# A change to a kernel

A Trainium2 kernel in Tile. Each change is traced through the code before it is run; then its result is given, and at the end why.

## The reference

~~~python
import math
import jax, jax.numpy as jnp
from jax import lax
import numpy as np
D_MODEL = 1024
BATCH = 1
SEQ = 1024
DEPTH = 1
EPS = 1e-6
Q_BLOCK = 128
H_A = 8
QK_NOPE = 128
QK_ROPE = 64
V_DIM = 128
Q_LORA = 256
KV_LORA = 128
ROPE_THETA = 10000.0
H_B = 16
KV_B = 4
GROUP = H_B // KV_B
HD_B = 64
WINDOW = 128
NUM_BUCKETS = 32
MAX_DISTANCE = 128
D_FF = 2816
CONV_W = 3
W_IN_SIZES = (Q_LORA, KV_LORA + QK_ROPE, H_B * HD_B, KV_B * HD_B, KV_B * HD_B, D_MODEL, D_MODEL)
W_IN_COLS = sum(W_IN_SIZES)
W_IN_SPLITS = tuple(int(s) for s in np.cumsum(W_IN_SIZES)[:-1])
kernel_name = "hybrid_mla_swa_gated_convffn_encoder"
def rms_norm(x, g):
    xf = x.astype(jnp.float32)
    y = xf * lax.rsqrt(jnp.mean(xf * xf, axis=-1, keepdims=True) + EPS)
    return (y * g.astype(jnp.float32)).astype(x.dtype)
def apply_rope(x, positions):
    half = QK_ROPE // 2
    inv_freq = ROPE_THETA ** (-jnp.arange(half, dtype=jnp.float32) / half)
    ang = positions.astype(jnp.float32)[:, None] * inv_freq[None, :]
    cos = jnp.cos(ang)[None, :, None, :]
    sin = jnp.sin(ang)[None, :, None, :]
    xf = x.astype(jnp.float32)
    x1, x2 = xf[..., :half], xf[..., half:]
    out = jnp.concatenate([x1 * cos - x2 * sin, x2 * cos + x1 * sin], axis=-1)
    return out.astype(x.dtype)
def t5_bucket(rel):
    nb = NUM_BUCKETS // 2
    max_exact = nb // 2
    base = (rel > 0).astype(jnp.int32) * nb
    n = jnp.abs(rel)
    nf = jnp.maximum(n, 1).astype(jnp.float32)
    large = max_exact + (jnp.log(nf / max_exact) / math.log(MAX_DISTANCE / max_exact)
                         * (nb - max_exact)).astype(jnp.int32)
    large = jnp.minimum(large, nb - 1)
    return base + jnp.where(n < max_exact, n, large)
def mla_branch(q_lat, kv_lat, positions, q_a_norm_g, w_q_b, kv_a_norm_g, w_kv_b):
    B, S, _ = q_lat.shape
    q = (rms_norm(q_lat, q_a_norm_g) @ w_q_b).reshape(B, S, H_A, QK_NOPE + QK_ROPE)
    q = jnp.concatenate([q[..., :QK_NOPE], apply_rope(q[..., QK_NOPE:], positions)], axis=-1)
    c_kv, k_rope = kv_lat[..., :KV_LORA], kv_lat[..., KV_LORA:]
    kv = (rms_norm(c_kv, kv_a_norm_g) @ w_kv_b).reshape(B, S, H_A, QK_NOPE + V_DIM)
    k_nope, v = kv[..., :QK_NOPE], kv[..., QK_NOPE:]
    k_rope = apply_rope(k_rope[:, :, None, :], positions)
    k = jnp.concatenate([k_nope, jnp.broadcast_to(k_rope, (B, S, H_A, QK_ROPE))], axis=-1)
    scale = 1.0 / math.sqrt(QK_NOPE + QK_ROPE)
    nblk = S // Q_BLOCK
    qb = q.reshape(B, nblk, Q_BLOCK, H_A, QK_NOPE + QK_ROPE).transpose(1, 0, 2, 3, 4)
    def attend(q_blk):
        s = jnp.einsum('bqhd,bkhd->bhqk', q_blk, k, preferred_element_type=jnp.float32) * scale
        p = jax.nn.softmax(s, axis=-1).astype(v.dtype)
        return jnp.einsum('bhqk,bkhd->bqhd', p, v)
    o = lax.map(attend, qb)
    return o.transpose(1, 0, 2, 3, 4).reshape(B, S, H_A * V_DIM)
def window_branch(q, k, v, rel_bias, sinks):
    B, S, _ = q.shape
    q = q.reshape(B, S, KV_B, GROUP, HD_B)
    k = k.reshape(B, S, KV_B, HD_B)
    v = v.reshape(B, S, KV_B, HD_B)
    pad = ((0, 0), (WINDOW, WINDOW), (0, 0), (0, 0))
    kp = jnp.pad(k, pad)
    vp = jnp.pad(v, pad)
    span = Q_BLOCK + 2 * WINDOW
    a = jnp.arange(Q_BLOCK, dtype=jnp.int32)[:, None]
    c = jnp.arange(span, dtype=jnp.int32)[None, :]
    rel = c - WINDOW - a
    in_band = jnp.abs(rel) <= WINDOW
    bias = rel_bias[t5_bucket(rel)].astype(jnp.float32)
    bias = bias.transpose(2, 0, 1).reshape(KV_B, GROUP, Q_BLOCK, span)
    sink = sinks.astype(jnp.float32).reshape(1, KV_B, GROUP, 1, 1)
    scale = 1.0 / math.sqrt(HD_B)
    nblk = S // Q_BLOCK
    qb = q.reshape(B, nblk, Q_BLOCK, KV_B, GROUP, HD_B).transpose(1, 0, 2, 3, 4, 5)
    def attend(args):
        q_blk, n = args
        start = n * Q_BLOCK
        k_blk = lax.dynamic_slice_in_dim(kp, start, span, axis=1)
        v_blk = lax.dynamic_slice_in_dim(vp, start, span, axis=1)
        key_pos = start - WINDOW + c
        valid = in_band & (key_pos >= 0) & (key_pos < S)
        s = jnp.einsum('bqhgd,bkhd->bhgqk', q_blk, k_blk,
                       preferred_element_type=jnp.float32) * scale + bias
        s = jnp.where(valid, s, -1e30)
        sink_col = jnp.broadcast_to(sink, (B, KV_B, GROUP, Q_BLOCK, 1))
        p = jax.nn.softmax(jnp.concatenate([s, sink_col], axis=-1), axis=-1)[..., :span]
        return jnp.einsum('bhgqk,bkhd->bqhgd', p.astype(v_blk.dtype), v_blk)
    o = lax.map(attend, (qb, jnp.arange(nblk, dtype=jnp.int32)))
    return o.transpose(1, 0, 2, 3, 4, 5).reshape(B, S, H_B * HD_B)
def conv_ffn(h, w_up, conv_w, conv_b, w_down):
    u = h @ w_up
    up = jnp.pad(u, ((0, 0), (1, 1), (0, 0)))
    u = up[:, :-2] * conv_w[0] + up[:, 1:-1] * conv_w[1] + up[:, 2:] * conv_w[2] + conv_b
    g, val = u[..., :D_FF], u[..., D_FF:]
    return (jax.nn.silu(g) * val) @ w_down
def setup_inputs(seed: int = 0) -> dict:
    key = jax.random.key(seed)
    ks = jax.random.split(key, 20)
    f32 = jnp.float32
    L = DEPTH
    def nrm(k, shape, scale):
        return jax.random.normal(k, shape, f32) * scale
    def gain(k, shape):
        return 1.0 + 0.05 * jax.random.normal(k, shape, f32)
    return {
        "x": jax.random.normal(ks[0], (BATCH, SEQ, D_MODEL), f32),
        "positions": jnp.arange(SEQ, dtype=jnp.int32),
        "norm1_g": gain(ks[1], (L, D_MODEL)),
        "w_in": nrm(ks[2], (L, D_MODEL, W_IN_COLS), D_MODEL ** -0.5),
        "q_a_norm_g": gain(ks[3], (L, Q_LORA)),
        "w_q_b": nrm(ks[4], (L, Q_LORA, H_A * (QK_NOPE + QK_ROPE)), Q_LORA ** -0.5),
        "kv_a_norm_g": gain(ks[5], (L, KV_LORA)),
        "w_kv_b": nrm(ks[6], (L, KV_LORA, H_A * (QK_NOPE + V_DIM)), KV_LORA ** -0.5),
        "rel_bias": nrm(ks[7], (NUM_BUCKETS, H_B), 0.5),
        "sinks": nrm(ks[8], (L, H_B), 0.5),
        "w_out": nrm(ks[9], (L, D_MODEL, D_MODEL), D_MODEL ** -0.5),
        "norm2_g": gain(ks[10], (L, D_MODEL)),
        "w_up": nrm(ks[11], (L, D_MODEL, 2 * D_FF), D_MODEL ** -0.5),
        "conv_w": nrm(ks[12], (L, CONV_W, 2 * D_FF), CONV_W ** -0.5),
        "conv_b": nrm(ks[13], (L, 2 * D_FF), 0.02),
        "w_down": nrm(ks[14], (L, D_FF, D_MODEL), D_FF ** -0.5),
        "final_norm_g": gain(ks[15], (D_MODEL,)),
    }
def reference(x, positions, norm1_g, w_in, q_a_norm_g, w_q_b, kv_a_norm_g, w_kv_b, rel_bias,
              sinks, w_out, norm2_g, w_up, conv_w, conv_b, w_down, final_norm_g):
    for l in range(DEPTH):
        h = rms_norm(x, norm1_g[l])
        proj = h @ w_in[l]
        q_lat, kv_lat, q_b, k_b, v_b, gate_a, gate_b = jnp.split(proj, W_IN_SPLITS, axis=-1)
        o_a = mla_branch(q_lat, kv_lat, positions, q_a_norm_g[l], w_q_b[l],
                         kv_a_norm_g[l], w_kv_b[l])
        o_b = window_branch(q_b, k_b, v_b, rel_bias, sinks[l])
        mixed = jax.nn.sigmoid(gate_a) * o_a + jax.nn.sigmoid(gate_b) * o_b
        x = x + mixed @ w_out[l]
        x = x + conv_ffn(rms_norm(x, norm2_g[l]), w_up[l], conv_w[l], conv_b[l], w_down[l])
    return rms_norm(x, final_norm_g)
_drawn_inputs = setup_inputs
def setup_inputs(seed=0):
    import zlib
    import numpy as np
    out = dict(_drawn_inputs(seed))
    spreads = {}
    factors = {'norm1_g': 6.766,
     'q_a_norm_g': 8.0,
     'kv_a_norm_g': 8.0,
     'sinks': 8.0,
     'conv_b': 22.712,
     'norm2_g': 8.0}
    for name, (base, spread) in spreads.items():
        noise = np.random.default_rng([zlib.crc32(name.encode()), seed]).standard_normal(out[name].shape)
        drawn = base * np.exp(spread * noise) if base else spread * noise
        out[name] = __import__('jax').numpy.asarray(drawn.astype(out[name].dtype))
    for name, factor in factors.items():
        out[name] = (out[name] * factor).astype(out[name].dtype)
    return out
~~~

## The kernel

This version passes the check below. Parts that the changes do not touch are left out, as marked.

~~~python
import math
from contextlib import ExitStack
import numpy as np
import concourse.bass as bass
import concourse.tile as tile
from concourse import mybir
from concourse._compat import with_exitstack
from concourse.masks import make_identity
F32 = mybir.dt.float32
BF16 = mybir.dt.bfloat16
F32R = mybir.dt.float32r
I32 = mybir.dt.int32
# ... lines 13 to 15 left out
PSUM = bass.MemoryType.PSUM
P = 128
S = 1024
D = 1024
NT = S // P
KD = D // P
EPS = 1e-6
H_A = 8
NOPE = 128
# ... lines 25 to 32 left out
D_FF = 2816
NF = D_FF // P
SPAN = P + 2 * WINDOW
LAT = Q_LORA + KV_LORA + ROPE
# ... lines 37 to 40 left out
C_GB = C_GA + D
# ... lines 42 to 49 left out
MAGIC = 12582912.0
PI_IN = 3.1415925
def f32(ap):
    return ap.bitcast(F32)
@with_exitstack
def encoder_layer(ctx, tc, x, positions, norm1_g, w_in, q_a_norm_g, w_q_b, kv_a_norm_g, w_kv_b,
                  rel_bias, sinks, w_out, norm2_g, w_up, conv_w, conv_b, w_down, final_norm_g,
                  onehot, freq, out):
    nc = tc.nc
    x, w_in, w_q_b, w_kv_b = x[0], w_in[0], w_q_b[0], w_kv_b[0]
    w_out, w_up, conv_w, w_down, out = w_out[0], w_up[0], conv_w[0], w_down[0], out[0]
    cp = ctx.enter_context(tc.tile_pool(name="cp", bufs=1))
    wp = ctx.enter_context(tc.tile_pool(name="wp", bufs=1))
# ... lines 63 to 69 stand in the diff
    qr_d = [dp.tile([P, H_A, 512], F32, name=f"qr_d{j}") for j in range(2)]
    lat_d = dp.tile([NT, P, Q_LORA + KV_LORA], F32, name="lat_d")
    wqk_d = dp.tile([2, P, H_A, P], F32, name="wqk_d")
    wq_v = w_q_b.rearrange("(k p) (h c) -> p k h c", p=P, c=NOPE + ROPE)
    kv_w = w_kv_b.rearrange("p (h c) -> p h c", c=NOPE + VD)
    def weights(src, a, b, pool=None):
        raw = wp.tile([P, a, b], F32, tag="raw", bufs=2, name="raw")
        nc.sync.dma_start(raw, src)
        n = 4 if pool is None else 1
        hi = (pool or wp).tile([P, a, b], F32R, tag="whi", bufs=n, name="whi")
        lo = (pool or wp).tile([P, a, b], F32R, tag="wlo", bufs=n, name="wlo")
        nc.scalar.copy(hi, raw)
        nc.gpsimd.tensor_tensor(lo, raw, f32(hi), op=ALU.subtract)
        return hi, lo
    def weights4(src, a, b, c):
        raw = wp.tile([P, a, b, c], F32, tag="raw", bufs=2, name="raw")
        for i in range(a):
            nc.sync.dma_start(raw[:, i], src[:, i])
        hi = wp.tile([P, a, b, c], F32R, tag="whi", bufs=4, name="whi")
        lo = wp.tile([P, a, b, c], F32R, tag="wlo", bufs=4, name="wlo")
        nc.scalar.copy(hi, raw)
        nc.gpsimd.tensor_tensor(lo, raw, f32(hi), op=ALU.subtract)
        return hi, lo
    def columns(w, c0, n, pool=None):
        k = w.shape[0] // P
        return weights(w[:, c0:c0 + n].rearrange("(k p) c -> p k c", p=P), k, n, pool)
    def split(hi, lo, src):
        nc.scalar.copy(hi, src)
        nc.vector.tensor_tensor(lo, src, f32(hi), op=ALU.subtract)
    def three(ps, terms):
        n = len(terms)
        for i, (a, b) in enumerate(terms):
            nc.tensor.matmul(ps, a, b, start=(i == 0), stop=(i == n - 1))
# ... lines 103 to 114 left out
    def row(pool, src, n, name):
        t = pool.tile([P, n], F32, name=name)
        nc.sync.dma_start(t, bass.AP(src.tensor, src.offset, [[0, P], [1, n]]))
# ... lines 118 to 120 left out
    cosv = cp.tile([P, NT, hr], F32, name="cosv")
    sinv = cp.tile([P, NT, hr], F32, name="sinv")
    kr = cp.tile([P, NT, ROPE], F32, name="kr")
    c_kr = Q_LORA + KV_LORA
    def rope(dst, src, cs, sn, t1, t2):
        for lo_, sign in ((0, -1.0), (hr, 1.0)):
            a, b = src[..., lo_:lo_ + hr], src[..., hr - lo_:ROPE - lo_]
            nc.vector.tensor_tensor(t1[..., lo_:lo_ + hr], a, cs, op=ALU.mult)
            nc.vector.scalar_tensor_tensor(t2[..., lo_:lo_ + hr], b, sign, sn, op0=ALU.mult, op1=ALU.mult)
        nc.vector.tensor_tensor(dst, t1, t2, op=ALU.add)
# ... lines 131 to 135 left out
    for j in range(2):
        ht_h.append(big([P, KD, 512], f"ht_h{j}"))
        ht_l.append(big([P, KD, 512], f"ht_l{j}"))
    with ExitStack() as p0:
        rp = p0.enter_context(tc.tile_pool(name="rp", bufs=1))
        ps = p0.enter_context(tc.tile_pool(name="ps0", bufs=1, space=PSUM))
        xts = []
        n1row = rp.tile([P, D], F32, name="n1row")
        wl = []
        def load_x(i):
            xts.append(rp.tile([P, D], F32, tag="xt", bufs=4, name="xt"))
            nc.sync.dma_start(xts[i], x[i * P:(i + 1) * P, :])
        def load_wl(j):
            raw = rp.tile([P, 2, LAT], F32, tag="wraw", bufs=4, padded_shape=[P, 2, 512], name="wlraw")
            nc.sync.dma_start(raw, w_in[2 * P * j:2 * P * (j + 1), :LAT].rearrange("(k p) c -> p k c", p=P))
            hi = rp.tile([P, 2, LAT], F32R, name=f"wlhi{j}")
            lo = rp.tile([P, 2, LAT], F32R, name=f"wllo{j}")
            nc.vector.tensor_copy(hi, raw)
            eng = nc.vector if j % 2 else nc.gpsimd
            eng.tensor_tensor(lo, raw, f32(hi), op=ALU.subtract)
            wl.append((hi, lo))
        warm = ps.tile([P, 512], F32, tag="pj", bufs=4, name="warm")
        for _ in range(WARM):
# ... lines 159 to 161 left out
        load_x(0)
        nc.sync.dma_start(n1row, bass.AP(norm1_g.tensor, norm1_g.offset, [[0, P], [1, D]]))
        load_wl(0)
        load_wl(1)
        load_x(1)
        load_wl(2)
        load_wl(3)
        for i in range(2, 4):
            load_x(i)
        def normed(i):
            if i == len(xts):
                load_x(i)
            xt = xts[i]
            tok = slice(i * P, (i + 1) * P)
# ... lines 176 to 180 left out
            pt = ps.tile([P, KD, P], F32, tag="pt", bufs=2, name="pt")
            for k in range(KD):
                nc.tensor.transpose(pt[:, k, :], xt[:, k * P:(k + 1) * P], ident)
            hf, tok = i // 4, slice(i % 4 * P, (i % 4 + 1) * P)
# ... lines 185 to 208 left out
        def absorb_load():
            for src in (wq_v[:, 0, :, :NOPE], wq_v[:, 1, :, :NOPE], kv_w[:, :, :NOPE]):
                raw = rp.tile([P, H_A, NOPE], F32, tag="wraw", bufs=4, name="wqn")
# ... lines 212 to 227 left out
        for i in range(NT):
# ... lines 229 to 239 left out
            tok = slice(i % 4 * P, (i % 4 + 1) * P)
            pj = ps.tile([P, 512], F32, tag="pj", bufs=4, name="pj")
            terms = []
            for k in range(KD):
                wh, wlo = wl[k // 2][0][:, k % 2, :], wl[k // 2][1][:, k % 2, :]
# ... lines 245 to 285 left out
    with ExitStack() as pa:
        ap_ = pa.enter_context(tc.tile_pool(name="ap_", bufs=1, reuse_waits="tile"))
        ps = pa.enter_context(tc.tile_pool(name="psA", bufs=1, space=PSUM, reuse_waits="tile"))
        def project(w, hf, post):
            hi, lo = w()
            pj = ps.tile([P, 512], F32, tag="pj", bufs=3, name="pj")
            tok = slice(hf * 512, (hf + 1) * 512)
# ... lines 293 to 337 left out
        def gates(t, name, c0):
            w = once(c0 + t * P)
            def post(pj, tok):
                hf = tok.start // 512
# ... lines 342 to 351 left out
        def values():
            wv = [columns(w_in[4 * P * j:4 * P * (j + 1)], C_V, KV_B * HD_B) for j in range(2)]
            for i in range(NT):
                tok = slice(i % 4 * P, (i % 4 + 1) * P)
                pj = ps.tile([P, 512], F32, tag="pj", bufs=3, name="pv")
                pv = pj[:, :KV_B * HD_B]
                terms = []
                for k in range(KD):
                    wh, wlo = wv[k // 4][0][:, k % 4, :], wv[k // 4][1][:, k % 4, :]
# ... lines 361 to 365 left out
        def rotated():
            wr = weights4(wq_v[:, :, :, NOPE:], 2, H_A, ROPE)
            def turn(*srcs):
                pt = ps.tile([P, 512], F32, tag="sc", bufs=2, name="ptq")
# ... lines 370 to 389 left out
            def prep(i):
                tok = slice(i * P, (i + 1) * P)
# ... lines 392 to 403 left out
            for i in range(NT):
# ... lines 405 to 408 left out
                terms = []
# ... lines 410 to 443 left out
        def s1(t, n):
# ... lines 445 to 459 left out
            for j in range(2):
                sc = ps.tile([P, 512], F32, tag="sc", bufs=2, name="sc")
                three(sc[:, :w], [(qss[t][j][:, q0], kws[g][0][:, kc]), (qss[t][j][:, q0], kws[g][1][:, kc])])
                nc.vector.tensor_tensor_reduce(
                    out=st[:, j, SPAN - w:SPAN], in0=sc[:, :w], in1=bt[:, j, c0:c0 + w], scale=-1.0,
                    scalar=nsink[:, 2 * t + j:2 * t + j + 1], op0=ALU.add, op1=ALU.min,
# ... lines 466 to 472 left out
        def s2(t, n):
            st = sts.pop((t, n))
            _, nk = around(n)
            w = nk * P
            pt = ps.tile([P, 4, 2, P], F32, tag="pt", bufs=1, name="ptw")
            for c in range(nk):
                for j in range(2):
                    c0 = SPAN - w + c * P
                    nc.tensor.transpose(pt[:, c, j, :], st[:, j, c0:c0 + P], ident)
            pth = ap_.tile([P, 3, 2, P], F32R, tag="pth", bufs=2, name="pth")
            ptl = ap_.tile([P, 3, 2, P], F32R, tag="ptl", bufs=2, name="ptl")
            split(pth[:, :nk], ptl[:, :nk], pt[:, :nk])
            pts_[t, n] = pth, ptl
        def s3(t, n):
            pth, ptl = pts_.pop((t, n))
            lo_k, nk = around(n)
            g = t // 2
            hf, nn = n // 4, n % 4
            if nn == 0:
                obs[t, hf] = ap_.tile([P, 512], F32, tag="ob", bufs=3, name="ob")
            ob = obs[t, hf]
            q0 = slice(nn * P, (nn + 1) * P)
            po = ps.tile([P, 512], F32, tag="po", bufs=1, name="po")
            terms = []
            for c in range(nk):
                v = vw[:, lo_k + c, g, :]
                terms += [(v, pth[:, c]), (v, ptl[:, c])]
            pov = po[:, :2 * P].rearrange("p (j q) -> p j q", q=P)
            three(pov, terms)
            t2 = ap_.tile([HD_B, 2, P], F32, tag="t2", bufs=2, name="t2")
            nc.scalar.copy(t2, pov[HD_B:])
            for j in range(2):
                nc.vector.tensor_tensor(ob[j * HD_B:(j + 1) * HD_B, q0], pov[:HD_B, j], t2[:, j], op=ALU.add)
            if n == NT - 1:
                for hf in range(2):
                    ob = obs.pop((t, hf))
                    nc.vector.tensor_tensor(ob, ob, gts.pop((t, "b", hf)), op=ALU.mult)
                    nc.sync.dma_start(mb_d[t][:, hf * 512:(hf + 1) * 512], ob)
        def drain(gen):
            for _ in gen:
                pass
        rot = rotated()
        next(rot)
        for _ in values():
            next(rot, None)
# ... lines 518 to 524 left out
        def steps():
            for t in range(KD):
                gb, ga = gates(t, "b", C_GB), gates(t, "a", C_GA)
                if t < KD - 1:
                    q_ = queries(t + 1)
                    gens = [gb[0], gb[1], ga[0], q_[0], ga[1], q_[1]]
                    total = 24
                    if t % 4 == 3:
                        gens += keys((t + 1) // 2)
                        total = 32
                else:
                    gens = [gb[0], ga[0], gb[1], ga[1], dense_start()]
                    total = 20
                chain_ = (None for gen in gens for _ in gen)
                done, pos = 0, 0
                for n in range(NT):
                    for stage in range(3):
                        if stage == 0:
                            if n + 1 < NT:
                                s1(t, n + 1)
                            elif t + 1 < KD:
# ... lines 546 to 550 left out
                        elif t > 0:
                            s3(t - 1, NT - 1)
                        pos += 1
                        while done < math.ceil(total * pos / 24):
                            next(chain_, None)
                            done += 1
                    if n == NT - 1:
                        drain(chain_)
                    yield t, n
        todo = steps()
        with tc.manual_schedule(engines={mybir.EngineType.PE}):
            while next(todo) != (KD - 1, MANUAL):
                pass
        drain(todo)
# ... lines 565 to 573 stand in the diff
        lt_h, lt_l = lt["h"], lt["l"]
        scale = 1.0 / math.sqrt(NOPE + ROPE)
        wqk = {}
        qs = {}
        def absorbing(u):
            h = u % H_A
            return weights4(wqk_d.rearrange("k p h c -> p k h c")[:, :, h:h + 4, :], 2, 4, P)
        wqk[0] = absorbing(0)
        def absorbed(u, tag="pj"):
            h, hf = u % H_A, u // H_A
            qh, ql = qs[u] = [bp.tile([P, 512], F32R, tag="q", bufs=4, name="q") for _ in range(2)]
            tok = slice(hf * 512, (hf + 1) * 512)
            if tag == "pj":
                pj = ps.tile([P, 512], F32, tag="pj", bufs=1, name="pjq")
            else:
                pj = ps.tile([P, S], F32, tag="sc", bufs=2, name="pjs")[:, :512]
            terms = []
            for k in range(2):
                wh, wlo = [w[:, k, h % 4] for w in wqk[u // 4]]
                terms += [(wh, lt_h[:, k, tok]), (wh, lt_l[:, k, tok]), (wlo, lt_h[:, k, tok])]
            three(pj, terms)
            split(qh, ql, pj)
        pes = {}
        def scores(i):
# ... lines 598 to 600 left out
            q0 = slice(qt * P, (qt + 1) * P)
            sc = ps.tile([P, S], F32, tag="sc", bufs=2, name="sc")
            for kf in range(2):
                kc = slice(kf * 512, (kf + 1) * 512)
                three(sc[:, kc], [(qh[:, q0], lt_h[:, 2, kc]), (qh[:, q0], lt_l[:, 2, kc]), (ql[:, q0], lt_h[:, 2, kc]),
                                  (qr[:, h, q0], lt_h[:, 3, kc]), (qr[:, h, q0], lt_l[:, 3, kc])])
            nm = cp.tile([P, 1], F32, tag="nmb", bufs=4, name="nmb")
            nc.vector.tensor_reduce(nm, sc, axis=AX.X, op=ALU.max, negate=True)
# ... lines 609 to 611 left out
            pe = pes[i] = bp.tile([P, S], F32, tag="p", bufs=3, name="p")
            nc.scalar.activation(pe, sc, AF.Exp, bias=nms, scale=scale, accum_out=sm)
            ri = cp.tile([P, 1], F32, tag="rib", bufs=4, name="rib")
            nc.vector.reciprocal(ri, sm)
            nc.gpsimd.tensor_tensor(pe, pe, ri.broadcast_to([P, S]), op=ALU.mult)
        pT = {}
        def turned(i):
            u, qt = i // 4, i % 4
            pe = pes.pop(i)
            if qt == 0:
                pT[u] = [[bp.tile([P, 4, 512], F32R, tag="pT", bufs=4, name="pT") for _ in range(2)] for _ in range(2)]
            qq = slice(qt * P, (qt + 1) * P)
            for gk in range(2):
                pt = ps.tile([P, 4, P], F32, tag="pt", bufs=2, name="pt")
                for c in range(4):
                    kcol = (gk * 4 + c) * P
                    nc.tensor.transpose(pt[:, c, :], pe[:, kcol:kcol + P], ident)
                split(pT[u][0][gk][:, :, qq], pT[u][1][gk][:, :, qq], pt)
        ocs = {}
        def weighted(u):
            th, tl = pT.pop(u)
            po = ps.tile([P, 512], F32, tag="po", bufs=1, name="po")
            terms = []
            for gk in range(2):
                for c in range(4):
                    vh, vl = ct[0][:, gk * 4 + c, :], ct[1][:, gk * 4 + c, :]
                    terms += [(vh, th[gk][:, c, :]), (vh, tl[gk][:, c, :]), (vl, th[gk][:, c, :])]
            three(po, terms)
            oh_, ol_ = [bp.tile([P, 512], F32R, tag="oc", bufs=2, name="oc") for _ in range(2)]
            split(oh_, ol_, po)
            ocs[u] = oh_, ol_
        def mixed(u):
            h, hf = u % H_A, u // H_A
            tok = slice(hf * 512, (hf + 1) * 512)
            oh_, ol_ = ocs.pop(u)
            pj = ps.tile([P, 512], F32, tag="pj", bufs=1, name="pjo")
            wh, wlo = wv[0][:, h, :], wv[1][:, h, :]
            three(pj, [(wh, oh_), (wh, ol_), (wlo, oh_)])
            gat = bp.tile([P, 512], F32, tag="gat", bufs=1, name="gat")
            nc.sync.dma_start(gat, ga_d[h][:, tok])
# ... lines 652 to 662 stand in the diff
        cv = craw.rearrange("p (t c) -> p t c", c=KV_LORA)
        nc.sync.dma_start(cv, lat_d.rearrange("t p c -> p t c")[:, :, Q_LORA:])
        ct = [bp.tile([P, NT, KV_LORA], F32R, name=f"ct{j}") for j in range(2)]
        split(ct[0], ct[1], cv)
        wvr = wp.tile([P, H_A, VD], F32, tag="raw", bufs=2, name="wvr")
        nc.sync.dma_start(wvr, kv_w[:, :, NOPE:])
        wv = [bp.tile([P, H_A, VD], F32R, name=f"wv{j}") for j in range(2)]
        nc.scalar.copy(wv[0], wvr)
        nc.gpsimd.tensor_tensor(wv[1], wvr, f32(wv[0]), op=ALU.subtract)
        scores(1)
        ni = H_A * NT
        for i in range(ni):
            u, qt = i // 4, i % 4
            if i + 2 < ni:
                scores(i + 2)
            if qt == 0 and u > 0:
                weighted(u - 1)
            turned(i)
            if qt == 0 and u + 1 < ni // 4:
                absorbed(u + 1)
            if qt == 1 and u > 0:
# ... lines 684 to 703 stand in the diff
        ps = pc.enter_context(tc.tile_pool(name="psC", bufs=1, space=PSUM, reuse_waits="tile"))
        n2row = xp.tile([P, D], F32, name="n2row")
        cwr = cc.tile([2 * NF, 4, P], F32, name="cwr")
        for j in range(4):
            src = conv_w[j] if j < 3 else conv_b[0]
            nc.sync.dma_start(cwr[:, j], src.rearrange("(f p) -> f p", p=P))
        turns = {}
        def second(i, xt):
            hn = cc.tile([P, D], F32, tag="hn", bufs=2, name="hn")
            ss = cp.tile([P, 1], F32, tag="ss", bufs=4, name="ss2")
            nc.scalar.activation(hn, xt, AF.Square, accum_out=ss)
            r = rstd_of(cp, ss, D)
            nc.vector.scalar_tensor_tensor(hn, xt, r, n2row, op0=ALU.mult, op1=ALU.mult)
            pt = ps.tile([P, KD, P], F32, tag="pt", bufs=3, name="pt")
            for k in range(KD):
                nc.tensor.transpose(pt[:, k], hn[:, k * P:(k + 1) * P], ident)
            turns[i] = pt
            q = slice(i % 4 * P, (i % 4 + 1) * P)
            def put(c, src, eng):
                hi, lo = hs[c][:, 0, :, q], hs[c][:, 1, :, q]
                nc.scalar.copy(hi, src)
                sub(eng, lo, src, f32(hi))
            def part():
                return cc.tile([P, 4, P], F32, tag="tt", bufs=3, name="tt")
            if i < 4:
                put(B11, pt[:, :4], nc.vector)
                put(B21, pt[:, 4:], nc.vector)
                return
            p0 = turns.pop(i - 4)
            b11, b21, b12, b22 = p0[:, :4], p0[:, 4:], pt[:, :4], pt[:, 4:]
            c12 = part()
            nc.scalar.copy(c12, b12)
            t1 = part()
            sub(nc.vector, t1, c12, b11)
            put(T1, t1, nc.gpsimd)
            t3 = part()
            sub(nc.vector, t3, b22, c12)
            put(T3, t3, nc.gpsimd)
            put(B22, b22, nc.vector)
            t2 = part()
            add(nc.vector, t2, t3, b11)
            put(T2, t2, nc.gpsimd)
# ... lines 746 to 800 stand in the diff
                    nc.tensor.transpose(pt[:, j * 2 * NF:(j + 1) * 2 * NF], cwr[:, j], ident[:2 * NF, :2 * NF])
                nc.vector.tensor_copy(cw, pt[:, :8 * NF].rearrange("p (j f) -> p j f", f=2 * NF))
        second(*waiting)
    c1.close()
    ring = [0]
    def operand(shape, src, eng):
        pair = ring[0] % 2
        ring[0] += 1
        t = wp.tile([P, 2] + shape, F32R, tag=("whi", "wlo")[pair], bufs=4, name="op")
        nc.scalar.copy(t[:, 0], src)
        sub(eng, t[:, 1], src, f32(t[:, 0]))
        return t
    pairs = [(2 * j, 2 * j + 1) for j in range(NF // 2)]
# ... lines 814 to 816 left out
    def raw_down(pair):
        got = []
        for f in pair:
            if f == 0:
                a = wp.tile([P, S], F32, tag="raw", bufs=2, name="ra")
                w = wp.tile([P, D], F32, tag="raw", bufs=2, name="rw")
            elif f == 1:
                a = wp.tile([P, S], F32, tag="whi", bufs=4, name="ra")
                w = wp.tile([P, D], F32, tag="wlo", bufs=4, name="rw")
            else:
                a = dpool["de"].tile([P, S], F32, tag="ra", bufs=6, name="ra")
                w = dpool["de"].tile([P, D], F32, tag="rw", bufs=6, name="rw")
            nc.sync.dma_start(a, act_d[f])
# ... lines 830 to 833 left out
    def operand2(src, eng):
# ... lines 835 to 837 left out
        tag = ("whi", "wlo", "op2", "op2")[n]
        pool = wp if n < 2 else dpool["de"]
        t = pool.tile([P, 2, 512], F32R, tag=tag, bufs=4 if n < 2 else 10, name="op2")
        nc.scalar.copy(t[:, 0], src)
        sub(eng, t[:, 1], src, f32(t[:, 0]))
        return t
    def preps2(group):
# ... lines 845 to 849 left out
        for phase in range(7):
            got = []
            for pair in group:
# ... lines 853 to 856 left out
                b11, b12, b21, b22 = w0[:, :512], w0[:, 512:], w1[:, :512], w1[:, 512:]
                pt_ = parts
                if phase == 0:
                    got.append((operand2(a11, G), operand2(b11, V)))
                elif phase == 1:
                    got.append((operand2(a12, G), operand2(b21, V)))
                elif phase == 2:
                    add(G, part(pair, "s1"), a21, a22)
                    sub(G, part(pair, "t1"), b12, b11)
                    sub(G, part(pair, "s2"), pt_[pair, "s1"], a11)
                    sub(V, part(pair, "t2"), b22, pt_[pair, "t1"])
                    got.append((operand2(pt_[pair, "s2"], G), operand2(pt_[pair, "t2"], V)))
                elif phase == 3:
                    got.append((operand2(pt_[pair, "s1"], G), operand2(pt_[pair, "t1"], V)))
                elif phase == 4:
                    sub(G, part(pair, "s4"), a12, pt_[pair, "s2"])
                    got.append((operand2(pt_[pair, "s4"], G), operand2(b22, V)))
                elif phase == 5:
                    sub(G, part(pair, "s3"), a11, a21)
                    sub(V, part(pair, "t3"), b22, b12)
                    got.append((operand2(pt_[pair, "s3"], G), operand2(pt_[pair, "t3"], V)))
                else:
                    sub(G, part(pair, "t4"), b21, pt_[pair, "t2"])
                    got.append((operand2(a22, G), operand2(pt_[pair, "t4"], V)))
            yield got
    with ExitStack() as pd:
        dd = pd.enter_context(tc.tile_pool(name="dd", bufs=1, reuse_waits="tile"))
        ps = pd.enter_context(tc.tile_pool(name="psD", bufs=1, space=PSUM, reuse_waits="tile"))
        def raw_up(f, odd):
            pool, tag = ((wp, "raw"), (dd, "raw2"))[odd]
            t = pool.tile([P, KD, P], F32, tag=tag, bufs=2, name="wu")
            nc.sync.dma_start(t, w_up[:, f * P:(f + 1) * P].rearrange("(k p) c -> p k c", p=P))
            return t
        def preps(f):
            wg, wv_ = raw_up(f, f % 2), raw_up(NF + f, f % 2)
            a11, a12, a21, a22 = wg[:, :4], wg[:, 4:], wv_[:, :4], wv_[:, 4:]
            def part():
                return dd.tile([P, 4, P], F32, tag="s", bufs=4, name="s")
            yield operand([4, P], a11, nc.gpsimd)
            yield operand([4, P], a12, nc.gpsimd)
            s1_, s2_ = part(), part()
            add(nc.gpsimd, s1_, a21, a22)
            sub(nc.gpsimd, s2_, s1_, a11)
            yield operand([4, P], s2_, nc.gpsimd)
            yield operand([4, P], s1_, nc.gpsimd)
            s3_ = part()
            sub(nc.gpsimd, s3_, a11, a21)
            yield operand([4, P], s3_, nc.gpsimd)
            s4_ = part()
            sub(nc.gpsimd, s4_, a12, s2_)
# ... lines 907 to 913 stand in the diff
            nc.vector.scalar_tensor_tensor(t[:, :S - 1], c[:, 1:], cw[:, 2, f:f + 1], t[:, :S - 1],
                                           op0=ALU.mult, op1=ALU.add)
            return t
        def kept(bank):
            t = dd.tile([P, 512], F32, tag="k", bufs=4, name="k")
            nc.scalar.copy(t, bank)
            return t
        def product(bank, a, c, start):
            n = 0
            for k in range(4):
                for i, j in ((0, 0), (0, 1), (1, 0)):
                    nc.tensor.matmul(bank, a[:, i, k], hs[c][:, j, k], start=(start and n == 0), stop=(n == 11),
# ... lines 926 to 932 stand in the diff
        def operand_next():
            p = next(todo, None)
            if p is not None:
                ready.append(p)
            elif len(ready2) < 2:
                if not raws:
                    raw_down(pairs[0])
                else:
# ... lines 941 to 947 stand in the diff
            product(bx, operand_next(), B11, True)
# ... lines 949 to 954 stand in the diff
            p5 = kept(bz)
            product(bx, operand_next(), T3, False)
            add(nc.vector, cv[:, T1h], bx, p5)
            product(bz, operand_next(), B22, False)
            add(nc.vector, cg[:, T1h], bz, u2)
            tg = conv(cg, f)
            nc.scalar.activation(tg, tg, AF.Silu)
            product(bx, operand_next(), T4, False)
# ... lines 963 to 969 stand in the diff
        ps = pe_.enter_context(tc.tile_pool(name="psE", bufs=1, space=PSUM, reuse_waits="tile"))
        dpool["de"] = de
        x2 = [de.tile([P, D], F32, name=f"x2_{i}") for i in range(NT)]
# ... lines 973 to 978 stand in the diff
            ss = cp.tile([P, 1], F32, tag="ss", bufs=4, name="ss3")
            nc.scalar.activation(y, x2[i], AF.Square, accum_out=ss)
            r = rstd_of(cp, ss, D)
            if i < 4:
                nc.scalar.mul(y, x2[i], r)
                nc.gpsimd.tensor_tensor(y, y, fgrow, op=ALU.mult)
            else:
                nc.vector.scalar_tensor_tensor(y, x2[i], r, fgrow, op0=ALU.mult, op1=ALU.mult)
            nc.sync.dma_start(out[i * P:(i + 1) * P, :], y)
        for gi, group in enumerate(groups):
            last = gi == len(groups) - 1
            if gi + 1 < len(groups):
# ... lines 991 to 993 left out
            for phase, (bank, up_, outs) in enumerate((
                    ("x", True, (0, 0)), ("y", True, (0, 0)), ("x", False, (0, 1)), ("y", True, (1, 1)),
                    ("y", False, (0, 1)), ("x", False, (1, 1)), ("x", False, (1, 0)))):
                opers = ready2.pop(0)
                p = next(todo2, None)
                if p is not None:
                    ready2.append(p)
                for tp in range(4):
                    if up_:
                        banks[bank, tp] = ps.tile([P, 512], F32, tag=bank, bufs=4, name="b" + bank)
                    b_ = banks[bank, tp]
                    tok = slice(tp * P, (tp + 1) * P)
                    terms = []
                    for a, w in opers:
                        terms += [(a[:, 0, tok], w[:, 0]), (a[:, 0, tok], w[:, 1]), (a[:, 1, tok], w[:, 0])]
                    for j, (l_, r_) in enumerate(terms):
                        nc.tensor.matmul(b_, l_, r_, start=(up_ and j == 0), stop=(j == len(terms) - 1),
                                         skip_group_check=not up_)
                    i = outs[0] * 4 + tp
                    cols = slice(outs[1] * 512, (outs[1] + 1) * 512)
                    add(nc.vector, x2[i][:, cols], b_, x2[i][:, cols])
# ... lines 1015 to 1031 left out
_INS = ["x", "positions", "norm1_g", "w_in", "q_a_norm_g", "w_q_b", "kv_a_norm_g", "w_kv_b", "rel_bias", "sinks",
        "w_out", "norm2_g", "w_up", "conv_w", "conv_b", "w_down", "final_norm_g"]
_OUTS = [((1, S, D), "float32")]
def kernel(**inputs):
# ... lines 1036 to 1042 left out
    for name, a in given.items():
        arrays[f"in_{name}_dram"] = a
        args.append(nc.dram_tensor(f"in_{name}_dram", a.shape, mybir.dt.from_np(a.dtype), kind="ExternalInput").ap())
    for i, (shape, dtype) in enumerate(_OUTS):
        dt = mybir.dt.from_np(np.dtype(dtype))
        args.append(nc.dram_tensor(f"out_{i}_dram", shape, dt, kind="ExternalOutput").ap())
# ... lines 1049 to 1053 left out
~~~

## The check

Each version is built for the chip and then run in the instruction-level simulator with its race detector on. The run must end, and the outputs must be finite and agree with the reference within bounds. A version can fail by a data race, a semaphore race, a deadlock, NaN or inf, wrong values, a read of memory that it has not written, or a refusal by the build. The simulator fills memory that was never written with NaN and refuses most reads of bytes that still belong to an earlier tile. Tile gives a tile its slot at its first write; tiles of one tag take their slots in the order in which the code first writes them, while other ready work may be reordered; a deadlock over slots is found when the kernel is built.

## Change 1, to the kernel above

~~~diff
--- before.py
+++ after.py
@@ -63,7 +63,7 @@
     dp = ctx.enter_context(tc.tile_pool(name="dp", bufs=1, space=bass.MemoryType.DRAM))
     ga_d = [dp.tile([P, S], F32, name=f"ga_d{t}") for t in range(KD)]
     mb_d = [dp.tile([P, S], F32, name=f"mb_d{t}") for t in range(KD)]
-    mx_d = [dp.tile([2, KD, P, 512], F32, name=f"mx_d{j}") for j in range(2)]
+    mx_d = [dp.tile([P, 4, 2, KD, P], F32, name=f"mx_d{j}") for j in range(2)]
     tc_d = dp.tile([H_B, TW], F32, name="tc_d")
     tb_d = {}
     lt_d = [dp.tile([P, 4, S], F32, name=f"lt_d{j}") for j in range(2)]
@@ -565,9 +565,33 @@
         s3(KD - 1, NT - 1)
     c1 = ExitStack()
     cc1 = c1.enter_context(tc.tile_pool(name="cc1", bufs=1, reuse_waits="tile"))
-    def mixed_part():
-        return cc1.tile([P, KD, P], F32R, tag="mh", bufs=4, name="mh")
-    mparts = [mixed_part() for _ in range(4)]
+    def sub(eng, dst, a, b):
+        eng.tensor_tensor(dst, a, b, op=ALU.subtract)
+    def add(eng, dst, a, b):
+        eng.tensor_tensor(dst, a, b, op=ALU.add)
+    x2_d = [[dp.tile([P, 512], F32, name=f"x2_d{i}_{cf}") for cf in range(2)] for i in range(NT)]
+    tiles = [(0, i) for i in (1, 2, 3, 5, 6, 7, 0, 4)] + [(1, i) for i in (0, 4, 1, 5, 2, 3, 6, 7)]
+    wos = {0: [], 1: []}
+    mparts = {}
+    def load_mixed(n):
+        cf, i = tiles[n]
+        if cf == 1 and n < NT + 2:
+            return
+        t = mparts[i] = cc1.tile([P, 2, KD, P], F32R, tag="mh", bufs=2, name="mh")
+        for j in range(2):
+            nc.sync.dma_start(f32(t[:, j]), mx_d[i // 4][:, i % 4, j])
+    def out_product(n, py, xt):
+        cf, i = tiles[n]
+        cols = slice(cf * 512, (cf + 1) * 512)
+        m = mparts[i]
+        terms = []
+        for j, (wh, wlo) in wos[cf]:
+            for k in range(2):
+                mh, ml = m[:, 0, 2 * j + k], m[:, 1, 2 * j + k]
+                terms += [(mh, wh[:, k]), (mh, wlo[:, k]), (ml, wh[:, k])]
+        three(py, terms)
+        add(nc.vector, xt, py, xt)
+        nc.sync.dma_start(x2_d[i][cf], xt)
     with ExitStack() as pb:
         bp = pb.enter_context(tc.tile_pool(name="bp", bufs=1, reuse_waits="tile"))
         ps = pb.enter_context(tc.tile_pool(name="psB", bufs=1, space=PSUM, reuse_waits="tile"))
@@ -652,11 +676,14 @@
             mbt = bp.tile([P, 512], F32, tag="mbt", bufs=1, name="mbt")
             nc.sync.dma_start(mbt, mb_d[h][:, tok])
             nc.vector.tensor_tensor(gat, pj, gat, op=ALU.mult)
-            nc.gpsimd.tensor_tensor(mbt, mbt, gat, op=ALU.add)
+            (nc.vector if u == ni // 4 - 1 else nc.gpsimd).tensor_tensor(mbt, mbt, gat, op=ALU.add)
             mix = bp.tile([P, 2, 512], F32R, tag="mix", bufs=1, name="mix")
             nc.scalar.copy(mix[:, 0], mbt)
-            nc.gpsimd.tensor_tensor(mix[:, 1], mbt, f32(mix[:, 0]), op=ALU.subtract)
-            nc.gpsimd.dma_start(mx_d[hf].rearrange("j h p t -> h p j t")[h], f32(mix))
+            (nc.vector if u == ni // 4 - 1 else nc.gpsimd).tensor_tensor(mix[:, 1], mbt, f32(mix[:, 0]), op=ALU.subtract)
+            dst = mx_d[hf][:, :, :, h].rearrange("p i j t -> p j i t")
+            src = f32(mix).rearrange("p j (i t) -> p j i t", t=P)
+            for j in range(2):
+                (nc.sync if u == ni // 4 - 1 else nc.gpsimd).dma_start(dst[:, j], src[:, j])
         absorbed(0, "sc")
         scores(0)
         craw = bp.tile([P, S], F32, tag="p", bufs=3, name="craw")
@@ -684,20 +711,27 @@
                 mixed(u - 1)
             if qt == 2 and u % 4 == 1 and u + 3 < ni // 4:
                 wqk[(u + 3) // 4] = absorbing(u + 3)
+            if i in (ni - 16, ni - 14, ni - 12, ni - 7):
+                j = len(wos[0])
+                wos[0].append((j, columns(w_out[2 * P * j:2 * P * (j + 1)], 0, 512)))
+            if i == ni - 12:
+                load_mixed(0)
+                load_mixed(1)
+            if i == ni - 3 or i == ni - 1:
+                n = int(i == ni - 1)
+                tok = slice(tiles[n][1] * P, (tiles[n][1] + 1) * P)
+                xt = bp.tile([P, 512], F32, tag="q", bufs=4, name="xt")
+                nc.sync.dma_start(xt, x[tok, :512])
+                out_product(n, ps.tile([P, S], F32, tag="sc", bufs=2, name="pyb")[:, :512], xt)
+                load_mixed(n + 2)
         u = ni // 4 - 1
         weighted(u)
         mixed(u)
     hq = c0.enter_context(tc.tile_pool(name="hq", bufs=1, side="right", reuse_waits="tile"))
     cw = cp.tile([P, 4, 2 * NF], F32, name="cw")
     hs = [big([P, 2, 4, 512], f"hs{j}") for j in range(4)]
-    wo_late = hq.tile([P, 2, 4, 512], F32R, tag="hs", bufs=3, name="wo_late")
     B11, B21, B22, T1, T2, T3, T4 = range(7)
-    x2_d = [[dp.tile([P, 512], F32, name=f"x2_d{i}_{cf}") for cf in range(2)] for i in range(NT)]
     act_d = [dp.tile([P, S], F32, name=f"act_d{f}") for f in range(NF)]
-    def sub(eng, dst, a, b):
-        eng.tensor_tensor(dst, a, b, op=ALU.subtract)
-    def add(eng, dst, a, b):
-        eng.tensor_tensor(dst, a, b, op=ALU.add)
     with ExitStack() as pc:
         xp = pc.enter_context(tc.tile_pool(name="xp", bufs=1, side="right", reuse_waits="tile"))
         cc = pc.enter_context(tc.tile_pool(name="cc", bufs=1, reuse_waits="tile"))
@@ -746,55 +780,40 @@
             t4 = part()
             sub(nc.vector, t4, b21, t2)
             put(T4, t4, nc.gpsimd)
-        def out_weights(cf, j, dst=None):
-            w = w_out[2 * P * j:2 * P * (j + 1)]
-            if dst is None:
-                return columns(w, cf * 512, 512)
-            raw = wp.tile([P, 2, 512], F32, tag="raw", bufs=2, name="raw")
-            nc.sync.dma_start(raw, w[:, cf * 512:(cf + 1) * 512].rearrange("(k p) c -> p k c", p=P))
-            nc.scalar.copy(dst[0], raw)
-            sub(nc.vector, dst[1], raw, f32(dst[0]))
-            return dst
-        wos = {0: [(j, out_weights(0, j)) for j in (0, 1)]}
-        wos[0] += [(j, out_weights(0, j, (wo_late[:, 0, 2 * j - 4:2 * j - 2], wo_late[:, 1, 2 * j - 4:2 * j - 2])))
-                   for j in (2, 3)]
-        wos[1] = [(j, out_weights(1, j)) for j in (2, 3)]
+        wo_raw = hq.tile([P, 4, 2, 512], F32, tag="hs", bufs=3, name="wo_raw")
+        for j in range(4):
+            nc.sync.dma_start(wo_raw[:, j], w_out[2 * P * j:2 * P * (j + 1), 512:].rearrange("(k p) c -> p k c", p=P))
         waiting = None
-        tiles = [(0, i) for i in range(NT)] + [(1, i) for i in (0, 4, 1, 5, 2, 6, 3, 7)]
-        loaded = []
-        def load_tile(cf, i):
-            cols = slice(cf * 512, (cf + 1) * 512)
-            mh, ml = [mparts.pop(0) if mparts else mixed_part() for _ in range(2)]
-            for j, t in enumerate((mh, ml)):
-                nc.sync.dma_start(f32(t), mx_d[i // 4].rearrange("j k p t -> j p k t")[j][:, :, i % 4 * P:(i % 4 + 1) * P])
-            xt = xp.tile([P, D], F32, tag="xt", bufs=3, name="xt")
+        xts = {}
+        def load_x(n):
+            cf, i = tiles[n]
+            xt = xts[n] = xp.tile([P, D], F32, tag="xt", bufs=3, name="xt")
             if cf == 1:
                 nc.sync.dma_start(xt[:, :512], x2_d[i][0])
+            cols = slice(cf * 512, (cf + 1) * 512)
             nc.sync.dma_start(xt[:, cols], x[i * P:(i + 1) * P, cols])
-            loaded.append((mh, ml, xt))
-        load_tile(*tiles[0])
-        for n, (cf, i) in enumerate(tiles):
+        load_x(2)
+        for n in range(2, len(tiles)):
+            cf, i = tiles[n]
             if n + 1 < len(tiles):
-                load_tile(*tiles[n + 1])
-            cols = slice(cf * 512, (cf + 1) * 512)
+                load_x(n + 1)
+                if n > 2:
+                    load_mixed(n + 1)
             if n == NT:
-                wos[1] += [(j, out_weights(1, j)) for j in (0, 1)]
+                for j in range(4):
+                    hi = wp.tile([P, 2, 512], F32R, tag="whi", bufs=4, name="whi")
+                    lo = wp.tile([P, 2, 512], F32R, tag="wlo", bufs=4, name="wlo")
+                    nc.scalar.copy(hi, wo_raw[:, j])
+                    sub(nc.vector, lo, wo_raw[:, j], f32(hi))
+                    wos[1].append((j, (hi, lo)))
                 hs += [hq.tile([P, 2, 4, 512], F32R, tag="hs", bufs=3, name=f"hs{j}") for j in range(4, 7)]
-            mh, ml, xt = loaded.pop(0)
-            py = ps.tile([P, 512], F32, tag="py", bufs=2, name="py")
-            terms = []
-            for j, (wh, wlo) in wos[cf]:
-                for k in range(2):
-                    kk_ = 2 * j + k
-                    terms += [(mh[:, kk_], wh[:, k]), (mh[:, kk_], wlo[:, k]), (ml[:, kk_], wh[:, k])]
-            three(py, terms)
-            add(nc.vector, xt[:, cols], py, xt[:, cols])
-            nc.sync.dma_start(x2_d[i][cf], xt[:, cols])
+            xt = xts.pop(n)
+            out_product(n, ps.tile([P, 512], F32, tag="py", bufs=2, name="py"), xt[:, cf * 512:(cf + 1) * 512])
             if cf == 1:
                 if waiting is not None:
                     second(*waiting)
                 waiting = i, xt
-            if n == 1:
+            if n == 3:
                 nc.sync.dma_start(n2row, bass.AP(norm2_g.tensor, norm2_g.offset, [[0, P], [1, D]]))
                 pt = ps.tile([P, S], F32, tag="pt", bufs=3, name="ptc")
                 for j in range(4):
@@ -907,7 +926,10 @@
             yield operand([4, P], s4_, nc.gpsimd)
             yield operand([4, P], a22, nc.gpsimd)
         def conv(c, f):
-            t = dd.tile([P, S], F32, tag="t", bufs=3, name="t")
+            if f == NF - 1:
+                t = wp.tile([P, S], F32, tag="whi", bufs=4, name="t")
+            else:
+                t = dd.tile([P, S], F32, tag="t", bufs=3, name="t")
             nc.scalar.activation(t, c, AF.Identity, bias=cw[:, 3, f:f + 1], scale=cw[:, 1, f:f + 1])
             nc.vector.scalar_tensor_tensor(t[:, 1:], c[:, :S - 1], cw[:, 0, f:f + 1], t[:, 1:],
                                            op0=ALU.mult, op1=ALU.add)
@@ -926,7 +948,9 @@
                                      skip_group_check=not start)
                     n += 1
         LEAD = 4
-        todo = (p for f in range(NF) for p in preps(f))
+        gens = [preps(f) for f in range(NF)]
+        first = [0, 0, 1, 1] + [0] * 5 + [1] * 5
+        todo = (p for g in [(next(gens[f]) for f in first)] + gens[2:] for p in g)
         todo2 = (p for group in groups for p in preps2(group))
         ready2 = []
         ready = [next(todo) for _ in range(LEAD)]
@@ -941,7 +965,7 @@
                     ready2.append(next(todo2))
             return ready.pop(0)
         T0h, T1h = slice(0, 512), slice(512, S)
-        for f in range(NF):
+        def unit(f):
             bx, by, bz = [ps.tile([P, 512], F32, tag=t, bufs=2, name=t) for t in ("bx", "by", "bz")]
             cg = dd.tile([P, S], F32, tag="c", bufs=3, name="cg")
             cv = dd.tile([P, S], F32, tag="c", bufs=3, name="cv")
@@ -949,6 +973,7 @@
             p1 = kept(bx)
             product(by, operand_next(), B21, True)
             add(nc.vector, cg[:, T0h], by, p1)
+            yield
             product(bx, operand_next(), T2, False)
             u2 = kept(bx)
             product(bz, operand_next(), T1, True)
@@ -963,7 +988,18 @@
             nc.scalar.copy(cv[:, T0h], bx)
             tv = conv(cv, NF + f)
             nc.vector.tensor_tensor(tg, tg, tv, op=ALU.mult)
-            (nc.gpsimd if f == NF - 1 else nc.sync).dma_start(act_d[f], tg)
+            if f < NF - 1:
+                nc.sync.dma_start(act_d[f], tg)
+            else:
+                last_act.append(tg)
+            yield
+        last_act = []
+        units = [unit(f) for f in range(NF)]
+        for f in (0, 1, 0, 1):
+            next(units[f])
+        for f in range(2, NF):
+            next(units[f])
+            next(units[f])
     c0.close()
     with ExitStack() as pe_:
         de = pe_.enter_context(tc.tile_pool(name="de", bufs=1, reuse_waits="tile"))
@@ -973,6 +1009,7 @@
         for i in range(NT):
             for cf in range(2):
                 nc.sync.dma_start(x2[i][:, cf * 512:(cf + 1) * 512], x2_d[i][cf])
+        nc.sync.dma_start(act_d[NF - 1], last_act[0])
         fgrow = row(de, final_norm_g, D, "fgrow")
         def finish(i):
             y = de.tile([P, D], F32, tag="ra", bufs=6, name="y")
~~~

### Trace

1. The hunks in order.
- `mx_d` becomes two DRAM tiles of `[P, 4, 2, KD, P]`.
- `sub`, `add` and `x2_d` move up. `tiles` is reordered, and `mparts` becomes a dict with tag "mh", bufs=2. `load_mixed` and `out_product` are new.
- `mixed` writes `mx_d` through new views with two DMAs. The last unit uses the vector and sync engines.
- The pb loop gains four `columns` loads (raw/whi/wlo), `load_mixed` calls, and two output products on PSUM tag "sc" with xt in tag "q".
- `wo_late` goes. `wo_raw` takes tag "hs" and is split at n == NT.
- The pc loop starts at n = 2 and the `n2row` load moves to n == 3.
- `conv` puts its last gate tile in wp "whi".
- The first two up units interleave, with a matching order of `todo`.
- The last act store moves after the x2 loads.

2. Layout of `mx_d`. `mx_d[hf][:, :, :, h]` has shape [128, 4, 2, 128], and the rearrange gives p j i t. `dst[:, j]` is [128, 4, 128], and `src[:, j]` splits 512 tokens into (4, 128). The read `mx_d[i // 4][:, i % 4, j]` is [128, 8, 128], the shape of `t[:, j]`. Head h sits in dim 3 on both sides, so the values agree wherever both have run.

3. "mh" space. Before: 4 tiles of 8·128·4 = 4096 bytes, 16384 in all. Now: 2 tiles of 2·8·128·4 = 8192 bytes, again 16384. No growth.

4. Do the four `columns` calls fit in "whi" with 4 slots? ni = 64, so they come at i = 48, 50, 52 and 57. `wqk[3]` was made at u = 9, qt = 2 (i = 38). Its last reader is `absorbed(15)` at i = 56. At 48, 50 and 52 three tiles join `wqk[3]`, making four. The fourth `columns`, at i = 57, needs the slot whose readers were all emitted at 56. It waits only on earlier work, so no cycle forms.

5. When is `mx_d` complete? `mixed(u - 1)` runs at qt == 1, so `mixed(7)` comes at i = 4·8 + 1 = 33. That finishes hf = 0, because hf = u // 8. For hf = 1, u runs 8 to 15. `mixed(14)` comes at i = 4·15 + 1 = 61. `mixed(15)` comes only after the loop, in `u = ni // 4 - 1; weighted(u); mixed(u)`. It writes h = 15 % 8 = 7 of `mx_d[1]`.

6. Which tiles are loaded inside the loop? `tiles` begins (0,1), (0,2), (0,3), (0,5).
- i = 52: `load_mixed(0)` and `load_mixed(1)` take tokens 1 and 2, from `mx_d[0]`, complete since i = 33.
- i = 61: n = 0, and `load_mixed(n + 2)` takes tiles[2] = (0,3), from `mx_d[0]`. Complete.
- i = 63: n = `int(i == ni - 1)` = 1, and `load_mixed(3)` takes tiles[3] = (0,5). Here 5 // 4 = 1, so the source is `mx_d[1][:, 1, j]` with all eight heads.

7. Does anything put `mixed(15)` ahead of that last load? It stands inside the `for i in range(ni)` body; `weighted(15)` and `mixed(15)` follow the loop. Dependencies follow the order in which the code accesses the tile, so this read finds writers for heads 0 to 6 of hf 1 and none for head 7. The later write becomes a write after the read and must wait for it. The "mh" slot gives no delay past `mixed(15)` either: with bufs=2 it needs only the release of tiles[1], whose reader `out_product(1, ...)` was emitted just before. Heads 0 to 6 are in place and head 7 (128×128 values, hi and lo) is not.

8. Is the load repeated later with the complete data? In pc, `if n > 2: load_mixed(n + 1)` starts with index 4. `out_product(3, ...)` therefore uses `mparts[5]` as loaded at i = 63. Its terms reach kk = 7 through j = 3, k = 1: `m[:, 0, 7]` and `m[:, 1, 7]`. Never-written bytes enter a matmul, then `x2_d[5][0]`. Tile 5 is reloaded for cf = 1 only at index n = 11, too late for that product.

9. `mparts` across the passes: tiles 0 and 4 are indices 6 and 7, the last two "mh" slots. The `n < NT + 2` return keeps them for indices 8 and 9, whose tiles are (1,0) and (1,4). These match.

10. "hs": `wo_raw` is 4·2·512·4 = 16384 bytes, as `wo_late` was. It is read at n == NT before hs4 to hs6 are written, so the third of those waits on earlier reads only.

11. The last gate tile in "whi": `conv(cv, NF + f)` has f = 43, so only one tile goes there. The T4 operand was made earlier. LEAD = 4 leaves calls 4 to 6 of the last unit to `raw_down` and phase operands, and the tile waits on operands whose products precede it. The tag choice in `operand2` is left out and is not guessed.

12. Operand order: `first` gives units 0 and 1 two operands each, then five each. The unit calls 0, 1, 0, 1 consume 2, 2, 5, 5. These match. Each unit holds two "c" tiles against bufs=3. `cg` of both units is written before the first yield; `cv` is first written after it. At unit 0's second part the slots hold cg0, cg1 and cv0. Then cv1 reuses one freed by unit 0. No block follows.

13. Weighing: the certain fault is the load at i = 63, whose head 7 slice of `mx_d[1]` has no writer before it on any schedule. NaN would follow downstream in token tile 5, but the read of unwritten DRAM comes first. The forecast is a read of memory never written, with NaN in the output as its alternative appearance.

Verdict before the run: it reads memory that it has not written, or goes out of bounds (chance of passing: 4 in 100).

### Result

The version produced NaN or inf.

~~~text
NonfiniteError: mx_d1_80 has 16384 nan elements, 12.5%
~~~

## Trying a fix

Steps 6 and 7 found this fault. `mx_d1_80` is `mx_d[1]`; each DMA of `load_mixed(3)` reads 128·8·128 = 131072 elements, and head 7's missing 128·128 = 16384 are 12.5%. The load must follow `mixed(15)`; moving it leaves the reuse in step 9 intact.

~~~diff
--- before.py
+++ after.py
@@ -724,8 +724,10 @@
                 nc.sync.dma_start(xt, x[tok, :512])
                 out_product(n, ps.tile([P, S], F32, tag="sc", bufs=2, name="pyb")[:, :512], xt)
-                load_mixed(n + 2)
+                if n == 0:
+                    load_mixed(n + 2)
         u = ni // 4 - 1
         weighted(u)
         mixed(u)
+        load_mixed(3)
     hq = c0.enter_context(tc.tile_pool(name="hq", bufs=1, side="right", reuse_waits="tile"))
     cw = cp.tile([P, 4, 2 * NF], F32, name="cw")
~~~

The load of token tile 5 now follows the write of head 7, so its DMAs wait for all eight heads. Every later load from `mx_d[1]` is in pc. The "mh" order and its two slots are unchanged: index 3 takes the slot that `out_product(1, ...)` releases. No space is added. A remaining risk is a second fault the NaN hid, most likely around the late act store and the "whi" slot of the last gate tile. Chance of passing: 86 in 100.

The patched version passed the check.

The run confirms the move: with the load after `mixed(15)` the check passes, and no second fault shows in the simulator; the patched version was not run on a chip. The patch cures the fault, since the load now has head 7's writer before it. It gives up the fourth early load's overlap with the tail of the last unit; the other three early loads stay in the loop. The guard `if n == 0:` and the added call `load_mixed(3)` were tested together.

## Why change 1 failed

Dependencies follow the order in which the code makes the accesses, so a load emitted before the last writer does not wait for it; the later write can only wait for the read. The kernel before the change issued all its `mx_d` loads after `mixed(15)`, which protected them. On a chip head 7 of that tile would hold whatever the DRAM held before, so `out_product(3, ...)` would add terms made from those bytes (not run).

The trace in hindsight. The forecast was right about the cause; steps 5 to 7 decided it and hold. Step 13 names the right read but the wrong form of report: it put a read of memory never written first, with NaN in the output as the alternative, while the message reports NaN in `mx_d1` itself. Step 11 left part of `operand2` open. The patched version, which keeps that code, passed.

To carry over. When a change moves loads of a DRAM buffer into the loop that still fills it, list for each early load the slice it reads and the call that writes that slice's last part. A writer that the code calls after a load, later in the loop or past it, leaves a hole in that load if the slice that the load reads includes the part it writes.
